# A change to a kernel

A Trainium2 kernel in raw Bass. Each change is traced through the code before it is run; then its result is given, and at the end why.

## The inputs

From the reference program:

~~~python
D_MODEL = 1024
BATCH = 1
SEQ = 256
DEPTH = 2
HEAD_DIM = 64
ROPE_THETA = 10000.0
NORM_EPS = 1e-6
NEG = -1e30
BRANCH_W = D_MODEL // 2
N_BRANCH = 4
NSA_HEADS = BRANCH_W // HEAD_DIM
NSA_KV = 2
NSA_R = NSA_HEADS // NSA_KV
CMP_LEN = 32
CMP_STRIDE = 16
CMP_HIDDEN = 256
SEL_LEN = 64
SEL_TOPK = 16
NSA_WINDOW = 512
SEL_Q_CHUNK = 32
FORCE_BONUS = 1e3
SWA_HEADS = BRANCH_W // HEAD_DIM
SWA_KV = 2
SWA_R = SWA_HEADS // SWA_KV
SWA_WINDOW = 128
Q_BLOCK = 128
CONV_CH = BRANCH_W
CONV_WIDTH = 31
POOL_CH = BRANCH_W
POOL_WINDOWS = (2, 4, 8, 16)
POOL_GROUPS = 4
POOL_GROUP_CH = POOL_CH // POOL_GROUPS
D_FF = ((8 * D_MODEL // 3) + 127) // 128 * 128
FFN_CONV_WIDTH = 3
IN_SIZES = (
    NSA_HEADS * HEAD_DIM,
    3 * 2 * NSA_KV * HEAD_DIM,
    3 * NSA_HEADS,
    SWA_HEADS * HEAD_DIM,
    2 * SWA_KV * HEAD_DIM,
    2 * CONV_CH,
    POOL_CH,
)
IN_COLS = sum(IN_SIZES)
DEPTH_2 = 1
CTX_LEN = 256
GRID_W = 64
SSD_HEADS = 16
SSD_HEAD_DIM = 64
SSD_GROUPS = 2
OFF_Z = 0
def setup_inputs(seed=0):
    out = dict(first_inputs(seed))
    for name, value in second_inputs(seed + 1).items():
        if name != "x":
            out[name + "_2"] = value
    return out
def setup_inputs(seed=0):
    import zlib
    import numpy as np
    out = dict(_drawn_inputs(seed))
    spreads = {}
    factors = {'swa_sinks': 4.641,
     'conv_b': 4.104,
     'conv_ln_b': 8.0,
     'ffn_conv_b': 4.75,
     'ctx_2': 8.0,
     'c_ctx_2': 7.734,
     'b_mod_2': 7.028,
     'conv_b_2': 8.0,
     'a_log_2': 3.998,
     'd_skip_2': 64.0,
     'ssd_norm_g_2': 28.351,
     'q_norm_g_2': 8.0,
     'k_norm_g_2': 8.0,
     'ln1_b_2': 2.768,
     'b_rg_2': 37.259,
     'b_re_2': 64.0,
     'ln2_b_2': 2.76}
    for name, (base, spread) in spreads.items():
        noise = np.random.default_rng([zlib.crc32(name.encode()), seed]).standard_normal(out[name].shape)
        drawn = base * np.exp(spread * noise) if base else spread * noise
        out[name] = jnp.asarray(drawn.astype(out[name].dtype))
    for name, factor in factors.items():
        out[name] = (out[name] * factor).astype(out[name].dtype)
    return out
~~~

## The kernel

This version passes the check below. Parts that the changes do not touch are left out, as marked.

~~~python
from contextlib import ExitStack
import numpy as np
import concourse.bass as bass
import concourse.mybir as mybir
F32 = mybir.dt.float32
F32R = mybir.dt.float32r
ALU = mybir.AluOpType
ACT = mybir.ActivationFunctionType
AX_X = mybir.AxisListType.X
P = 128
T = 256
TT = T // P
D = 1024
# ... lines 14 to 19 stand in the diff
EPS = 1e-6
SLOTS = 4
CH = 2048
DFF = 2816
FB = DFF // P
TAPS = 31
CMP_N = 15
N_LAYER_CHUNKS = 92
SPLITS = 3
HI_MIX, HI_FFN = 2, 4
AHEAD = 3
BLOCKS = 4
FFN_CHUNKS = FB + FB // 2
MODS = 6 * KD
MOD_STEPS = MODS // (4 * LAYERS)
def offsets(fields):
    at, out = 0, {}
    for name, width in fields:
        out[name] = (at, width)
        at += width
    return out, at
COLS, N_COLS = offsets([
    ("pos", 32), ("w2", 256), ("conv_w", 4 * TAPS), ("conv_b", 4),
    ("ln_g", 4), ("ln_b", 4), ("pool_w", 512), ("pool_s", 4), ("fw", 2 * FB * 3), ("fb", 2 * FB),
    ("w_ga", KD * 32),
])
ROWS, N_ROWS = offsets([("post_mix", D), ("pre_ffn", D), ("post_ffn", D), ("pre_mix", D), ("sinks", 8)])
CONST, N_CONST = offsets([
    ("ident", P), ("mhalf", 32), ("tri_u", P), ("tri_l", P), ("ones", P), ("full_causal", 2 * P), ("band", 2 * P),
# ... lines 49 to 52 left out
def constants():
# ... lines 54 to 60 left out
    put("ident", np.eye(P))
# ... lines 62 to 85 left out
class Jobs:
    def __init__(self, psum, filled, drained, region=REGION, ring=4):
        self.psum, self.filled, self.drained, self.region, self.ring = psum, filled, drained, region, ring
        self.jobs, self.turn, self.sum, self.next = {}, {}, {}, 0
    def plan(self, name, region=None, drains=1):
        if region is None:
            region, self.next = f"a{self.next % self.ring}", self.next + 1
        before, turn = self.sum.get(region, 0), self.turn.get(region, 0)
        self.jobs[name] = (region, turn + 1, before, before + drains)
        self.turn[region], self.sum[region] = turn + 1, before + drains
    def out(self, name):
        at, width = self.region[self.jobs[name][0]]
        return self.psum[:, at:at + width]
    def claim(self, pe, name):
        region, _, before, _ = self.jobs[name]
        if before:
            pe.wait_ge(self.drained[region], before)
    def fill(self, ins, name):
        ins.then_inc(self.filled[self.jobs[name][0]], 1)
    def wait_filled(self, eng, name):
        region, turn, _, _ = self.jobs[name]
# ... lines 107 to 109 left out
    def wait_drained(self, eng, name):
        region, _, _, after = self.jobs[name]
# ... lines 112 to 123 left out
ATT = [("slc", 0, 0, 384), ("win", 0, 1, 640), ("swa", 1, 2, 896)]
# ... lines 125 to 137 left out
FIRST_C, FIRST_BA, FIRST_BG, FIRST_GATE, FIRST_UP, FIRST_WO, FIRST_FFN, FIRST_DOWN = 8, 10, 12, 14, 30, 38, 42, 64
SPLIT_CHUNKS = [c for c, kind in enumerate(layer_chunks()) if kind == "split"]
HI_PLACE = [n % 2 for n in range(FIRST_FFN)] + [(2, 3, 0, 1)[k % 4] for k in range(FFN_CHUNKS - 4)] + [0, 1, 2, 3]
def plan_layer(jobs):
# ... lines 142 to 157 left out
    jobs.plan(("hidT", 0), "t", drains=2)
    jobs.plan("gaT")
    jobs.plan(("bg", 1))
    jobs.plan(("hidT", 1), "u", drains=2)
    for t in range(TT):
        jobs.plan(("rqT", t))
        jobs.plan(("rdT", t))
    jobs.before_rounds = {r: jobs.sum.get(r, 0) for r in ("a2", "a3")}
    for r, (a, t) in enumerate(ROUNDS):
        for g in range(2):
            jobs.plan(("S", r, g), ("s", "r")[g])
            if r:
                jobs.plan(("PT", r - 1, g), ("s", "r")[g])
    for g in range(2):
        jobs.plan(("PT", len(ROUNDS) - 1, g), ("s", "r")[g])
    for i in range(16):
        jobs.plan(("gate", i), ("a0", "a1")[i % 2])
        if i == 0:
            jobs.plan("kc", "a0", drains=3)
    for i in range(2):
        jobs.plan(("pool", i), ("t", "u")[i], drains=4)
    for t in range(TT):
        jobs.plan(("cs", t), ("u", "t")[t])
    jobs.plan("cpT", "u")
    for a, t in ROUNDS:
        if a >= 1:
            jobs.plan(("O", a, t), "u", drains=2)
    for i in range(MOD_STEPS // 2):
        jobs.plan(("mod", i), "t")
        jobs.plan(("modT", i), "t")
    for n in BRANCH_ORDER:
        for i in range(4):
            if (n, i) == CONV_BEFORE:
# ... lines 191 to 197 stand in the diff
            jobs.plan(("wo", c, t), ("s0", "s1", "t", "u")[2 * t + c])
    for t in range(TT):
        for c in range(2):
            jobs.plan(("hf", t, c))
    for j in range(FB):
        jobs.plan(("ffn", j))
    for i, r in zip(range(3, MOD_STEPS), ("s0", "s1", "t")):
        jobs.plan(("mod", i), r)
        jobs.plan(("modT", i), r)
# ... lines 207 to 215 stand in the diff
    drained = {r: sems(f"drained_{r}") for r in REGION}
    jobs = Jobs(psum, filled, drained)
    plan_layer(jobs)
    squares = sems("squares")
    rstd_ready = sems("rstd_ready")
    xg_ready = sems("xg_ready")
    normed_act, normed_dve = sems("normed_act"), sems("normed_dve")
    post_sq = sems("post_sq")
    kd_ready = sems("kd_ready")
    roped = sems("roped")
    flat_ready = sems("flat_ready")
    conv_done = sems("conv_done")
    stat_ready = sems("stat_ready")
    lnstd_ready = sems("lnstd_ready")
    pooled = sems("pooled")
    cmp_s = sems("cmp_s")
    cmp_e = sems("cmp_e")
    cmp_p = sems("cmp_p")
    weighed = sems("weighed")
    masked = sems("masked")
    exped = sems("exped")
    tail_sent = sems("tail_sent")
    gates_ready = sems("gates_ready")
    mixed = sems("mixed")
    ob_hi, ob_lo = sems("ob_hi"), sems("ob_lo")
    mix_hi, mix_lo = sems("mix_hi"), sems("mix_lo")
    hi_ready = sems("hi_ready")
    lo_dve = sems("lo_dve")
# ... lines 244 to 290 left out
    ident = K("ident")
# ... lines 292 to 317 left out
    def split_hi(act, n):
        before = user_before(n)
        if before is not None:
            c = SPLIT_CHUNKS[before[1]]
            act.wait_ge(used[c % SLOTS], before[0] * (N_LAYER_CHUNKS // SLOTS) + (c // SLOTS + 1))
        c = SPLIT_CHUNKS[n]
        act.wait_ge(landed[c % SLOTS], (l * (N_LAYER_CHUNKS // SLOTS) + (c // SLOTS + 1)) * 16)
        act.activation(hi_of(n), ring[:, c % SLOTS, :], ACT.Copy).then_inc(hi_ready, 1)
    def split_lo(eng, n):
        eng.wait_ge(hi_ready, n + 1)
        eng.tensor_tensor(low_of(n), ring[:, SPLIT_CHUNKS[n] % SLOTS, :], hi_of(n).bitcast(F32), ALU.subtract).then_inc(lo_dve, 1)
# ... lines 329 to 344 left out
    def tensor_program(pe):
        state = {"chunk": 0, "owed": None}
        def next_chunk():
            c = state["chunk"]
            state["chunk"] += 1
            pe.wait_ge(landed[c % SLOTS], (l * (N_LAYER_CHUNKS // SLOTS) + (c // SLOTS + 1)) * 16)
            return ring[:, c % SLOTS, :]
        def done_with(ins):
            ins.then_inc(used[(state["chunk"] - 1) % SLOTS], 1)
# ... lines 354 to 357 left out
        def release(name):
            assert state["owed"] is None
            state["owed"] = (state["chunk"] - 1) % SLOTS
        def transpose4(name, blocks):
            jobs.claim(pe, name)
            out = jobs.out(name)
            for i, b in enumerate(blocks):
                n = b.shape[1]
                mm = pe.transpose(out[0:n, i * P:(i + 1) * P], b, ident)
# ... lines 367 to 369 left out
        def mod_half(i, half):
# ... lines 371 to 373 left out
            chunk = next_chunk().rearrange("p (k n) -> p k n", k=4)
            for k in range(4):
                mm = pe.matmul(jobs.out(name)[32 * k:32 * k + 32, 0:512], mem["cvec"][:, 4 * half + k, :], chunk[:, k, :],
# ... lines 377 to 392 left out
        def next_split():
            n = split_at["n"]
            split_at["n"] += 1
            assert state["chunk"] == SPLIT_CHUNKS[n], (state, n)
            state["chunk"] += 1
            pe.wait_ge(lo_dve, n + 1)
            return hi_of(n), low_of(n)
        def keep_busy(n, name):
            jobs.claim(pe, name)
            for _ in range(n):
                pe.matmul(jobs.out(name)[:, 0:P], ident, ident, start=True, stop=True)
        def turn_normed(kind, turn, busy=0):
            keep_busy(busy, (kind, 0, 0))
# ... lines 406 to 467 left out
        def hid_half(kv, half):
            chunk = next_chunk().rearrange("p (l h) -> p l h", l=8)
# ... lines 470 to 472 left out
            for lp in range(8):
                mm = pe.matmul(jobs.out(("hid", kv))[32 * (lp % 4):32 * (lp % 4) + 32, 0:T], flat32[:, kv, 8 * half + lp, :],
                               chunk[:, lp, :], start=(half == 0 and lp < 4), stop=(half == 1 and lp >= 4))
# ... lines 476 to 540 left out
        def gate_chunks(n):
            for _ in range(n):
                i = gate_at["n"]
                if i < 16:
                    if i == PAD_GATE:
                        next_chunk()
                        pe.sem_inc(used[(state["chunk"] - 1) % SLOTS], 1)
# ... lines 548 to 556 left out
        def scores(r):
            a, t = ROUNDS[r]
            _, rq, rk, _ = ATT[a]
# ... lines 560 to 570 left out
        def turn_probs(r):
            a, t = ROUNDS[r]
            for g in range(2):
# ... lines 574 to 576 left out
                for kb in range(t + 1):
                    for j in range(4):
                        mm = pe.transpose(jobs.out(name)[:, (4 * kb + j) * P:(4 * kb + j + 1) * P], sc_of(r, g)[:, j, kb * P:(kb + 1) * P], ident)
# ... lines 580 to 596 left out
            for kb in range(t + 1):
                for g in range(2):
                    mm = pe.matmul(jobs.out(name)[64 * g:64 * g + 64, :], proj[:, kb, v + DH * g:v + DH * g + DH],
                                   pt[:, g, kb, :, :].rearrange("p j q -> p (j q)"), start=(a == 2 and kb == 0), stop=(a > 0 and kb == t),
                                   skip_group_check=True)
            if a > 0:
                jobs.fill(mm, name)
        for r, count in jobs.before_rounds.items():
            pe.wait_ge(drained[r], count)
        for r in range(len(ROUNDS) + 1):
            if r < len(ROUNDS):
                scores(r)
            gate_chunks(1)
            if r == 0:
                pool_mix()
                cmp_keys()
            if r == 1:
                cmp_out()
            if r >= 1:
                turn_probs(r - 1)
            gate_chunks(1)
            if r == 0:
                cmp_scores()
            if r >= 1:
                values(r - 1)
        gate_chunks(16)
        def conv_turns(n, i):
            if (n, i) == CONV_BEFORE:
# ... lines 625 to 632 stand in the diff
            for half in range(2):
                hi, lo = (part.rearrange("p (k n) -> p k n", k=4) for part in next_split())
                if half == 0:
                    if n == 1:
                        pe.wait_ge(ob_lo, TT)
                    for name in {0: [("O", 1, 0), ("O", 1, 1)], 3: [("O", 2, 0), ("O", 2, 1)], 2: [("pool", 0), ("pool", 1)],
                                 1: []}[n]:
                        jobs.wait_drained(pe, name)
                for i in range(2):
                    conv_turns(n, 2 * half + i)
                    name = ("up", n, 2 * half + i)
                    jobs.claim(pe, name)
                    for b in range(2):
                        out, fs = jobs.out(name)[:, b * T:(b + 1) * T], slice((2 * i + b) * P, (2 * i + b + 1) * P)
                        for k in range(4):
                            mm = pe.matmul(out, hi[:, k, fs], brS[n][:, 0, k, :], start=(k == 0), stop=False)
                            if k == 0:
                                carry(mm)
                            pe.matmul(out, hi[:, k, fs], brS[n][:, 1, k, :], start=False, stop=False)
                            mm = pe.matmul(out, lo[:, k, fs], brS[n][:, 0, k, :], start=False, stop=(k == 3))
                    jobs.fill(mm, name)
                release(name)
        for c in range(2):
            for half in range(2):
                hi, lo = (part.rearrange("p (k n) -> p k n", k=4) for part in next_split())
                for i in range(2):
                    pe.wait_ge(mix_lo, 2 * half + i + 1)
                for t in range(TT):
# ... lines 661 to 721 left out
        assert state["chunk"] == N_LAYER_CHUNKS and split_at["n"] == len(SPLIT_CHUNKS), (state, split_at)
        if l == LAYERS - 1:
            keep_busy(BUSY_END, ("down", 0, 0))
    def scalar_program(act, next_heads):
# ... lines 726 to 784 left out
        split_hi(act, FIRST_GATE)
# ... lines 786 to 790 left out
        split_hi(act, FIRST_GATE + 1)
# ... lines 792 to 800 left out
        def gate_out(n):
            for _ in range(n):
# ... lines 803 to 807 left out
        def gate_hi():
            split_hi(act, FIRST_GATE + gate_at["n"] + 1)
# ... lines 810 to 839 left out
        def gate_step(between=None):
# ... lines 841 to 845 left out
            if MOD_AFTER_GATE.get(done, (0, 0))[1] == 1:
# ... lines 847 to 854 left out
            if r >= 1:
                for g in range(2):
                    turned_out(r - 1, g)
            gate_step()
            if r == 0:
                cmp_exps()
            if r >= 1:
                out_copy(r - 1)
        def open_gates(n, blocks=4):
            g = gate_of[n][:, 0:blocks * 512]
            for i in range(blocks):
                jobs.wait_drained(act, ("gate", 4 * BRANCH_ORDER.index(n) + i))
            act.activation(g, g, ACT.Sigmoid).then_inc(gates_ready, 1)
        open_gates(BRANCH_ORDER[0])
        open_gates(BRANCH_ORDER[1])
        gate_out(1)
        gate_hi()
        open_gates(BRANCH_ORDER[2])
        gate_out(1)
        gate_hi()
        open_gates(BRANCH_ORDER[3], 2)
        for n in range(FIRST_UP + 2, FIRST_UP + 6):
            split_hi(act, n)
        for t in range(TT):
            jobs.wait_filled(act, ("obT", t))
            for b in range(4):
                jobs.drain(act.activation(acc[:, b, t * P:(t + 1) * P], jobs.out(("obT", t))[:, b * P:(b + 1) * P], ACT.Silu,
                                          scale=C("ln_g", b, b + 1), bias=C("ln_b", b, b + 1)), ("obT", t))
# ... lines 883 to 890 stand in the diff
            act.activation(mixS[:, 0, 2 * i:2 * i + 2, :], mixT[:, 2 * i:2 * i + 2, :], ACT.Copy).then_inc(mix_hi, 1)
        mix_high(0)
        mix_high(1)
        split_hi(act, FIRST_WO + 1)
        mix_high(2)
        mix_high(3)
        def post_square(kind, c, t):
            name = (kind, c, t)
            jobs.wait_filled(act, name)
            if c == 1:
                act.wait_ge(post_sq, (4 if kind == "down" else 0) + 2)
            act.activation(scratch_of[t], jobs.out(name), ACT.Square, accum_out=ss4[:, t, c:c + 1]).then_inc(post_sq, 1)
        for c in range(2):
            for n in range(FIRST_WO + 2 + 2 * c, FIRST_WO + 4 + 2 * c):
                split_hi(act, n)
            for t in range(TT):
                post_square("wo", c, t)
        squares_of(1)
        norm_first(1)
        load_rows(act, "post_ffn", D, R["post_ffn"], ffn_row_in)
        if next_heads:
            next_heads["load_pre"](act)
        high_parts("hf", hfT)
        split_hi(act, FIRST_FFN + 2)
        for j in range(FB + 1):
            if j < FB:
                jobs.wait_filled(act, ("ffn", j))
                if j >= 4:
# ... lines 919 to 928 left out
            if j < FB:
                if MOD_AFTER_FFN.get(j - 1, (0, 0))[1] == 1:
# ... lines 931 to 943 left out
    def vector_program(dve, next_heads):
# ... lines 945 to 1044 left out
        split_lo(dve, FIRST_GATE)
# ... lines 1046 to 1052 left out
        def conv_steps(n):
            for _ in range(n):
# ... lines 1055 to 1072 left out
        def pool_low():
            for i in range(2):
                region, _, before, _ = jobs.jobs[("pool", i)]
# ... lines 1076 to 1123 left out
                order.up(dve.tensor_tensor(d, d, sinkv[:, g, :], ALU.add))
                order.here(dve)
            order.up(dve.reciprocal(c, d))
            order.here(dve)
            if a < 2:
                order.up(dve.tensor_tensor(c, c, ga[:, t, 1 + a, :].rearrange("p (j g) -> p j g", g=2)[:, :, g], ALU.mult))
                order.here(dve)
            nk = (t + 1) * P
            s3 = sc_of(r, g)[:, :, 0:nk]
            dve.tensor_tensor(s3, s3, bc(c.unsqueeze(2), [P, 4, nk]), ALU.mult).then_inc(weighed, 1)
        def cmp_weigh():
            for t in range(TT):
                dve.wait_ge(cmp_e, t + 1)
                order.up(dve.tensor_reduce(cden[:, t, :], csc[:, t, :].rearrange("p (h n) -> p h n", h=8), AX_X, ALU.add))
                order.here(dve)
                order.up(dve.reciprocal(ccoef[:, t, :], cden[:, t, :]))
                order.here(dve)
                order.up(dve.scalar_tensor_tensor(out=ccoef[:, t, :], in0=ccoef[:, t, :], scalar=K("cmp_valid", t, t + 1),
                                                  in1=ga[:, t, 0, :], op0=ALU.mult, op1=ALU.mult))
                order.here(dve)
                s3 = csc[:, t, :].rearrange("p (h n) -> p h n", h=8)
                dve.tensor_tensor(s3, s3, bc(ccoef[:, t, :].unsqueeze(2), [P, 8, 16]), ALU.mult).then_inc(cmp_p, 1)
        def out_low(r):
            a, t = ROUNDS[r]
            if a > 0:
                region, _, before, _ = jobs.jobs[("O", a, t)]
                part = brS[(0, 0, 3)[a]][:, :, :, t * P:(t + 1) * P]
                dve.wait_ge(drained[region], before + 1)
# ... lines 1152 to 1157 stand in the diff
            if 2 * r - 1 in TURN_AFTER_GATE:
# ... lines 1159 to 1165 stand in the diff
            if r >= 2:
                out_low(r - 2)
            if r < len(ROUNDS):
                weigh(r, 0)
                weigh(r, 1)
            split_lo(dve, FIRST_GATE + 2 * r + 2)
            if 2 * r in TURN_AFTER_GATE:
                mod_in(TURN_AFTER_GATE[2 * r])
            if r == 0:
                cmp_mask()
            conv_steps(CONV_STEPS[r])
        split_lo(dve, FIRST_GATE + 15)
        out_low(len(ROUNDS) - 1)
        conv_steps(8)
        split_lo(dve, FIRST_UP)
        conv_steps(6)
        split_lo(dve, FIRST_UP + 1)
        def conv_norm():
            for t in range(TT):
                jobs.wait_filled(dve, ("convT", t))
                order.up(dve.bn_stats(stats[:, t, :], jobs.out(("convT", t))))
                order.here(dve)
                dve.bn_aggr(mv[:, t, :], stats[:, t, :]).then_inc(stat_ready, 1)
            for t in range(TT):
                dve.wait_ge(lnstd_ready, t + 1)
                jobs.drain(dve.tensor_scalar(ln_tm[:, t, :], jobs.out(("convT", t)), mv[:, t, 0:1], lnstd[:, t:t + 1],
                                             ALU.subtract, ALU.mult), ("convT", t))
        def mix_low(i):
            dve.wait_ge(mix_hi, i + 1)
            dve.tensor_tensor(mixS[:, 1, 2 * i:2 * i + 2, :], mixT[:, 2 * i:2 * i + 2, :], mixS[:, 0, 2 * i:2 * i + 2, :].bitcast(F32),
                              ALU.subtract).then_inc(mix_lo, 1)
        k = 0
        for bi, n in enumerate(BRANCH_ORDER):
            dve.wait_ge(gates_ready, bi + 1)
            for i in range(4):
                name = ("up", n, i)
                jobs.wait_filled(dve, name)
                g2 = gate_of[n][:, i * 512:(i + 1) * 512]
                if n == BRANCH_ORDER[-1] and i >= 2:
                    jobs.wait_drained(dve, ("gate", 12 + i))
                if bi == 0:
                    dst = mixT[:, 2 * i:2 * i + 2, :].rearrange("p b t -> p (b t)")
                else:
                    if k >= 2:
                        dve.wait_ge(mixed, k - 1)
                    dst = tmp[:, k % 2, :]
                    k += 1
                jobs.drain(dve.tensor_tensor(dst, jobs.out(name), g2, ALU.mult), name)
                if (n, i + 1) == CONV_BEFORE:
                    conv_norm()
                conv_steps(4)
                if i % 2 == 1:
                    chunk = 2 * bi + i // 2
                    if chunk == 4:
                        for t in range(TT):
                            dve.wait_ge(ob_hi, t + 1)
# ... lines 1222 to 1228 stand in the diff
                        mix_low(1)
        mix_low(2)
        mix_low(3)
        split_lo(dve, FIRST_WO + 1)
        def post_gain(kind, c, t):
            name = (kind, c, t)
            dve.wait_ge(post_sq, (4 if kind == "down" else 0) + 2 * c + t + 1)
            cs = slice(c * 512, (c + 1) * 512)
            jobs.drain(dve.tensor_tensor(tm[:, t, cs], jobs.out(name), R["post_mix" if kind == "wo" else "post_ffn"][:, cs], ALU.mult), name)
        def residual(kind, first):
            for t in range(TT):
                post_gain(kind, 1, t)
                for c in range(2):
                    jobs.wait_drained(dve, (kind, c, t))
                dve.wait_ge(rstd_ready, first + t)
                dve.scalar_tensor_tensor(out=x[:, t, :], in0=tm[:, t, :], scalar=rstd[:, 2 + t:3 + t], in1=x[:, t, :],
                                         op0=ALU.mult, op1=ALU.add).then_inc(x_ready, 1)
        dve.wait_ge(mix_rows_in, 16)
        for c in range(2):
            for n in range(FIRST_WO + 2 + 2 * c, FIRST_WO + 4 + 2 * c):
                split_lo(dve, n)
            if c == 0:
                for t in range(TT):
                    post_gain("wo", c, t)
        residual("wo", 3)
        gains(1)
        norm_second(1)
        low_parts("hf", 1, hfT)
# ... lines 1257 to 1286 left out
    def gpsimd_program(pool):
# ... lines 1288 to 1299 left out
                pool.wait_ge(post_sq, 4 * turn + 3 + t)
                chain(pool.tensor_tensor(msq[:, t:t + 1], ss4[:, t, 0:1], ss4[:, t, 1:2], ALU.add))
                chain(pool.tensor_scalar(msq[:, t:t + 1], msq[:, t:t + 1], 1.0 / D, EPS, ALU.mult, ALU.add))
                pool.tensor_tensor(rstd[:, 2 + t:3 + t], msq[:, t:t + 1], K("mhalf", 0, 1), ALU.pow).then_inc(rstd_ready, 1)
                pool.wait_ge(rstd_ready, 4 * turn + 2 + t + 1)
        pool.wait_ge(turner_in, 16)
        pre_roots(0)
        pool.wait_ge(cols_in, 16)
        for t in range(TT):
            jobs.wait_drained(pool, ("cd", t))
        pool.memset(flat32[:, :, :, 2 * CMP_N:32], 0.0).then_inc(flat_ready, 1)
        pool.wait_ge(flat_ready, 1)
        for m in range(4):
            kv = m // 2
            for par in range(2):
                src = cdT[64 * par:64 * par + 64, m, :].rearrange("p (n r) -> p n r", r=16)
                for half in range(2):
                    s = src[:, half:half + CMP_N, :].rearrange("p n (l r) -> p l n r", r=2)[:, :, :, par]
                    ps = C("pos", 16 * kv + 8 * half, 16 * kv + 8 * half + 8)[64 * par:64 * par + 64, :]
                    ins = pool.tensor_tensor(flat[64 * par:64 * par + 64, kv, 8 * half:8 * half + 8, m % 2, :], s,
                                             bc(ps.unsqueeze(2), [64, 8, CMP_N]), ALU.add)
                    if half == 1:
                        ins.then_inc(flat_ready, 1)
                    else:
                        order.up(ins)
            order.here(pool)
        def conv_roots():
            for t in range(TT):
                pool.wait_ge(stat_ready, t + 1)
# ... lines 1329 to 1338 stand in the diff
                dst = mixT[:, 2 * i:2 * i + 2, :].rearrange("p b t -> p (b t)")
                pool.tensor_tensor(dst, dst, tmp[:, k % 2, :], ALU.add).then_inc(mixed, 1)
                k += 1
        post_roots(0)
        pre_roots(1)
        for j in range(FB):
            u = hq[j % 2][:, (j // 2 % 2) * 512:(j // 2 % 2) * 512 + 512]
            pool.wait_ge(gelued, j + 1)
            if j:
                pool.wait_ge(f_ready, j)
            pool.tensor_tensor(f32, u[:, 0:T], u[:, T:2 * T], ALU.mult).then_inc(f_part, 1)
            pool.wait_ge(f_part, 2 * j + 1)
            pool.tensor_copy(fT[:, 0, j, :], f32).then_inc(f_part, 1)
            pool.wait_ge(f_part, 2 * j + 2)
            pool.tensor_tensor(fT[:, 1, j, :], f32, fT[:, 0, j, :].bitcast(F32), ALU.subtract).then_inc(f_ready, 1)
        post_roots(1)
    return dict(sync=sync_program, tensor=tensor_program, scalar=scalar_program, vector=vector_program, gpsimd=gpsimd_program,
                heads=dict(load_pre=load_pre, load_cols=load_cols, highs=highs_head, lows=lows_head), x_ready=x_ready, post_sq=post_sq)
HEADS = 16
DX = 12
SEQ_TILES = 4
ALPHA = 2.0 ** 0.25
LN_EPS = 1e-5
EXPERTS = 16
EXPERT_STEP = 4
N_BLOCK2_CHUNKS = 2 + 6 + 4 + 4 + 8
COLS2, N_COLS2 = offsets([("conv_w", 5 * DX), ("conv_b", DX), ("ssd_g", 8), ("ln1_g", 8), ("ln1_b", 8), ("w_dt", KD * 32), ("w_r", KD * 32)])
ROWS2, N_ROWS2 = offsets([("ln1_g", D), ("ln1_b", D), ("ln2_g", D), ("ln2_b", D), ("dtb", 32), ("alog", 32), ("qn", DH), ("kn", DH),
                          ("br", 20), ("skip", 16)])
# ... lines 1368 to 1378 left out
UNITS = [(t, g, quad) for t in range(TT) for g in range(2) for quad in range(2)]
# ... lines 1380 to 1382 left out
def plan_block2(jobs):
# ... lines 1384 to 1412 left out
    for n, (t, g, quad) in enumerate(UNITS):
        for d in range(2):
            jobs.plan(("aq", t, g, quad, d))
        if n > TURN_UNIT:
            jobs.plan(("qT", *divmod(n - TURN_UNIT - 1, 2)))
        if quad == 1:
            jobs.plan(("yd", t, g), "a3")
            for d in range(2):
                jobs.plan(("yo", t, g, d), ("t", "u")[d])
    for n, (t, b) in enumerate(PAIRS):
# ... lines 1423 to 1425 left out
        if b % 4 == 0:
            jobs.plan(("O", t, b // 4), ("a3", "a2")[b // 4], drains=2)
# ... lines 1428 to 1451 left out
MOE_ORDER = [("G", 0), ("U", 0), ("G", 1), ("U", 1), ("G", 2), ("D", 0), ("U", 2), ("D", 1), ("G", 3), ("U", 3), ("D", 2), ("D", 3)]
def block2(nc, mem, ring, ring_low, landed, used, wts, psum, sems, cols_dram, rows_dram, ctx_dram, out_dram):
# ... lines 1454 to 1456 left out
    jobs = Jobs(psum, filled, drained, region, ring=3)
# ... lines 1458 to 1520 left out
    dtr, dt, dtA, tmp_a, tmp_b = (small(128).rearrange("p (i h) -> p i h", i=4) for _ in range(5))
# ... lines 1522 to 1541 left out
    r8a, r8b, es, pe_, oh1, oh2, pm, wgt = (small2(8).rearrange("p (t g) -> p t g", t=2) for _ in range(8))
# ... lines 1543 to 1556 left out
    ident = K("ident")
# ... lines 1558 to 1560 left out
    def wait_expert(eng, step, part, e, what):
        r = expert_regions(e)["GU".index(part)]
        _, turn, free, done = jobs.jobs[(part, e)]
# ... lines 1564 to 1570 left out
    def split_hi(act, step, n):
        c = first_moe + n
        act.wait_ge(used[(c - SPLITS) % SLOTS], step * turns + ((c - SPLITS) // SLOTS + 1))
        act.wait_ge(landed[c % SLOTS], step * (turns * 16) + (c // SLOTS + 1) * 16)
        act.activation(split[:, n % SPLITS, 0, :], ring[:, c % SLOTS, :], ACT.Copy).then_inc(hi_ready, 1)
    def split_lo(dve, step, n):
        dve.wait_ge(hi_ready, step * len(MOE_ORDER) + (n + 1))
        dve.tensor_tensor(split[:, n % SPLITS, 1, :], ring[:, (first_moe + n) % SLOTS, :], split[:, n % SPLITS, 0, :].bitcast(F32),
                          ALU.subtract).then_inc(lo_ready, 1)
# ... lines 1580 to 1600 left out
    with nc.Block() as block:
        @block.sync
        def _(sp):
# ... lines 1604 to 1614 left out
        def _(pe):
            state = {"chunk": first, "owed": None}
            def next_chunk():
                c = state["chunk"]
                state["chunk"] += 1
# ... lines 1620 to 1625 left out
            def done_with(ins):
                ins.then_inc(used[(state["chunk"] - 1) % SLOTS], 1)
            def owe():
                assert state["owed"] is None
                state["owed"] = (state["chunk"] - 1) % SLOTS
            def transpose4(name, blocks, step=P):
                jobs.claim(pe, name)
                out = jobs.out(name)
                for i, b in enumerate(blocks):
                    mm = pe.transpose(out[0:b.shape[1], i * step:i * step + P], b, ident)
# ... lines 1636 to 1655 left out
            def next_parts():
                n = state["chunk"] - first
                state["chunk"] += 1
# ... lines 1659 to 1680 left out
            def tokens(kind, tiles, names, halves=(0, 1)):
                for half in halves:
                    chunk = next_chunk().rearrange("p (k n) -> p k n", k=4)
                    for tile, name in zip(tiles, names):
                        if half == 0:
                            jobs.claim(pe, name)
                        for k in range(4):
                            mm = pe.matmul(jobs.out(name), hT[:, 4 * half + k, tile * P:(tile + 1) * P], chunk[:, k, :],
# ... lines 1689 to 1733 left out
                    owe()
            pe.wait_ge(dt_ready, 1)
            jobs.claim(pe, "cum")
            for i in range(SEQ_TILES):
                out = jobs.out("cum")[:, 64 * i:64 * i + 64]
                mm = pe.matmul(out[:, 0:16], K("tri_u"), dtA[:, i, 0:16], start=True, stop=True)
                carry(mm)
                pe.matmul(out[:, 16:32], K("tri_l"), dtA[:, i, 16:32], start=True, stop=True)
                mm = pe.matmul(out[:, 32:64], K("ones"), dtA[:, i, :], start=True, stop=True)
            jobs.fill(mm, "cum")
            jobs.wait_drained(pe, "cum")
            jobs.claim(pe, "aT")
            for strip in range(2):
                for t in range(TT):
                    mm = pe.matmul(jobs.out("aT")[32 * strip:32 * strip + 32, t * P:(t + 1) * P], acs[:, 2 + t, 0:32], ident, start=True, stop=True)
            jobs.fill(mm, "aT")
            pe.wait_ge(xbc_ready, DX)
            for i in range(SEQ_TILES):
                for half in range(2):
                    transpose4(("xsT", i, half), [xbc_xs[:, 4 * half + b, i * P:(i + 1) * P] for b in range(4)])
                transpose4(("bT", i), [bcf[:, g, i * P:(i + 1) * P] for g in range(2)])
            tokens("z", (2, 3), [("z", 0, t) for t in range(TT)])
            pe.wait_ge(qk_ready, 3)
            for b in range(2):
                transpose4(("kT", b), [kv[:, i, b * P:(b + 1) * P] for i in range(SEQ_TILES)])
            for t in range(TT):
                jobs.claim(pe, ("cb", t))
                for g in range(2):
# ... lines 1762 to 1768 stand in the diff
                    jobs.claim(pe, ("st", n, g))
                    jobs.fill(pe.matmul(jobs.out(("st", n, g)), bt[:, i, g * P:(g + 1) * P], wx[:, n % 2, g * 512:(g + 1) * 512],
                                        start=True, stop=True), ("st", n, g))
            jobs.wait_drained(pe, "aT")
            def spread(t, g, quad):
                for d in range(2):
                    jobs.claim(pe, ("aq", t, g, quad, d))
                for h in range(4):
                    for d in range(2):
                        name, head, rows = ("aq", t, g, quad, d), 16 * d + 8 * g + 4 * quad + h, slice(32 * d, 32 * d + 32)
                        mm = pe.matmul(jobs.out(name)[:, h * P:(h + 1) * P], bc(ident[rows, 32 * d + head:32 * d + head + 1], [32, P]), aT[rows, t, :],
                                       start=True, stop=True)
                        if h == d == 0:
                            carry(mm)
                        if h == 3:
                            jobs.fill(mm, name)
# ... lines 1785 to 1794 stand in the diff
                    jobs.wait_drained(pe, ("qT", t, b // 4))
                for g in range(2):
                    jobs.claim(pe, ("S", n, g))
                for g in range(2):
                    jobs.fill(pe.matmul(jobs.out(("S", n, g)), qT[64 * g:64 * g + 64, b, t * P:(t + 1) * P], kT[64 * g:64 * g + 64, b // 4, :],
                                        start=True, stop=True), ("S", n, g))
# ... lines 1801 to 1806 stand in the diff
                    tokens("z", (2, 3), [("z", 1, t) for t in range(TT)], halves=(n,))
                if n > TURN_UNIT:
                    turn_queries(*divmod(n - TURN_UNIT - 1, 2))
                if n >= 2:
                    keep_busy(BUSY_UNIT, ("yd", t, g) if quad == 0 else ("yo", t, g, 0))
                if n == len(UNITS) - 1:
                    for b in range(2):
                        jobs.wait_drained(pe, ("kT", b))
                    head_scores(0)
                    head_scores(1)
                pe.wait_ge(m_ready, 2 * n + 2)
                if quad == 0:
                    jobs.claim(pe, ("yd", t, g))
                for h in range(4):
                    for d in range(2):
                        mm = pe.matmul(jobs.out(("yd", t, g))[:, (4 * quad + h) * DH:(4 * quad + h + 1) * DH],
                                       m[:, (2 * n + d) % 4, h * P:(h + 1) * P],
                                       xdt[:, 2 * t + d, (8 * g + 4 * quad + h) * DH:(8 * g + 4 * quad + h + 1) * DH],
                                       start=(d == 0), stop=(d == 1))
                if quad == 0:
                    mm.then_inc(m_used, 1)
                else:
                    jobs.fill(mm, ("yd", t, g))
                    pe.wait_ge(h_ready, 12)
                    for d in range(2):
                        jobs.claim(pe, ("yo", t, g, d))
                        mm = pe.matmul(jobs.out(("yo", t, g, d)), bcf[:, 2 + g, (2 + t) * P:(3 + t) * P],
                                       H[:, 2 * d + t, g * 512:(g + 1) * 512], start=True, stop=True)
                        jobs.fill(mm, ("yo", t, g, d))
# ... lines 1836 to 1902 left out
            out_products(6, hi6, lo6, 1, 1).then_inc(used[(state["chunk"] - 2) % SLOTS], 1)
# ... lines 1904 to 1906 left out
            pe.sem_inc(used[(state["chunk"] - 1) % SLOTS], 1)
            for t in range(TT):
                keep_busy(BUSY_NORM[t], ("hf", 0, t))
# ... lines 1910 to 1912 left out
            keep_busy(BUSY_NORM[2], "routeS")
# ... lines 1914 to 1938 left out
            def expert_out(step, n):
                _, e = MOE_ORDER[n]
# ... lines 1941 to 1957 left out
            def experts(step):
                for n, (part, e) in enumerate(MOE_ORDER):
# ... lines 1960 to 1965 left out
                    if isinstance(step, int):
                        weights_of_tokens(COMB_AFTER.get(n, ()))
# ... lines 1968 to 1973 left out
            def weights_of_tokens(pairs):
                for i in pairs:
                    jobs.wait_drained(pe, "combT")
                    jobs.claim(pe, ("combB", i))
                    for e in range(2):
                        mm = pe.matmul(jobs.out(("combB", i))[:, e * T:(e + 1) * T], bc(ident[0:16, 2 * i + e:2 * i + e + 1], [16, P]),
# ... lines 1980 to 1989 left out
        def _(act):
# ... lines 1991 to 2062 left out
            for n in range(len(UNITS)):
# ... lines 2064 to 2196 left out
        def _(dve):
# ... lines 2198 to 2350 left out
            def decay_diffs(n):
                t, g, quad = UNITS[n]
                for d in range(2):
                    name = ("aq", t, g, quad, d)
                    if 2 * n + d >= 4:
                        if UNITS[n - 2][2] == 0:
                            dve.wait_ge(m_used, (n - 2) // 2 + 1)
                        else:
                            jobs.wait_filled(dve, ("yd", *UNITS[n - 2][:2]))
# ... lines 2360 to 2370 left out
            def gather_y(t, g):
# ... lines 2372 to 2374 left out
                name = ("yd", t, g)
# ... lines 2376 to 2383 left out
            def add_y(t, g):
                yy = y[:, t, g * 512:(g + 1) * 512]
                jobs.wait_drained(dve, ("yd", t, g))
# ... lines 2387 to 2399 left out
            for n in range(len(UNITS)):
                decay_diffs(n)
                if n >= 1 and UNITS[n - 1][2] == 1:
                    gather_y(*UNITS[n - 1][:2])
                    add_y(*UNITS[n - 1][:2])
                    if UNITS[n - 1][1] == 1:
                        gate_y(UNITS[n - 1][0])
            top(0)
            top(1)
            def weighted_low(t, h):
                region_, _, before, _ = jobs.jobs[("O", t, h)]
# ... lines 2411 to 2413 left out
            for n in range(len(PAIRS)):
# ... lines 2415 to 2423 left out
                if n == 0:
                    gather_y(*UNITS[-1][:2])
                if n + 2 < len(PAIRS):
                    top(n + 2)
                if n == 1:
                    add_y(*UNITS[-1][:2])
                if n == 2:
                    gate_y(UNITS[-1][0])
# ... lines 2432 to 2451 left out
            for v, block in enumerate((16, 40)):
                for b in range(8):
                    ins = dve.tensor_scalar(wx[:, v, b * P:(b + 1) * P], ident, modT[:, block + b, 0:1], None, ALU.mult)
# ... lines 2455 to 2636 left out
        def _(pool):
# ... lines 2638 to 2663 left out
            for n, (t, g, quad) in enumerate(UNITS):
# ... lines 2665 to 2692 left out
def build_program(nc, x_in, ctx_in, cond, weights, cols, rows, cols2, rows2, const, out):
    with ExitStack() as ctx:
# ... lines 2695 to 2708 left out
        with ExitStack() as first:
# ... lines 2710 to 2731 left out
            for l in range(LAYERS):
# ... lines 2733 to 2740 left out
                layers.append(layer_block(nc, l, mem1, ring, ring_low, landed, used, weights, psum,
                                          lambda name, l=l: sems(f"{name}_{l}"), cols, rows, turner_in, placed, wait_x, wait_scratch))
            heads = [layer["heads"] for layer in layers[1:]] + [None]
            with nc.Block() as block:
                @block.sync
                def _(sp):
# ... lines 2747 to 2752 left out
                def _(act):
# ... lines 2754 to 2758 left out
                def _(pool):
# ... lines 2760 to 2765 left out
            with nc.Block() as block:
                @block.sync
                def _(sp):
# ... lines 2769 to 2775 left out
                def _(pe):
# ... lines 2777 to 2779 left out
                def _(act):
# ... lines 2781 to 2783 left out
                def _(dve):
# ... lines 2785 to 2787 left out
                def _(pool):
# ... lines 2789 to 2822 left out
def layer_inputs(l, i):
# ... lines 2824 to 2859 left out
    packed = np.concatenate([fields[name].reshape(P, width) for name, (_, width) in COLS.items()], 1)
    row = np.concatenate([i["norm_mix_post"][l], i["norm_ffn_pre"][l], i["norm_ffn_post"][l], i["norm_mix_pre"][l], pairs(i["swa_sinks"][l], 1)])
    return np.concatenate([c.reshape(-1, P, CH) for c in chunks]), packed, row[None, :]
def block2_inputs(i):
# ... lines 2864 to 2885 left out
    packed = np.concatenate([fields[name].reshape(P, width) for name, (_, width) in COLS2.items()], 1)
# ... lines 2887 to 2908 left out
~~~

## The check

Each version is built for the chip and then run in the instruction-level simulator with its race detector on. The run must end, and the outputs must be finite and agree with the reference within bounds. A version can fail by a data race, a semaphore race, a deadlock, NaN or inf, wrong values, a read of memory that it has not written, or a refusal by the build. The simulator fills memory that was never written with NaN and refuses most reads of bytes that still belong to an earlier tile. The race detector takes semaphore waits and drains, with what follows from them, as order. Queue order serves between TensorE's matmuls and transposes, except in the row-tile case below; on another engine it does not order a compute instruction's write after an earlier compute instruction's read, whatever the distance. It also counts as data races, when nothing orders them, two engines on one PSUM bank and 32-partition quadrant, reads included; two matmuls from different row tiles of one tiling mode into one bank and quadrant; and two Pool instructions in which different Q7 cores both read or both write the same 16 partitions, the cores being counted from each operand's start partition. A wait on an engine's compute instruction covers its earlier compute instructions. Most reads of SBUF or PSUM bytes last written under another tensor's name are refused, padding included.

## Change 1, to the kernel above

~~~diff
--- before.py
+++ after.py
@@ -14,6 +14,7 @@
 KD = D // P
 LAYERS = 2
 BUSY_TURN, BUSY_END, BUSY_NORM, BUSY_UNIT = (25, 31), 13, (8, 11, 7), 6
+BUSY_STATE, BUSY_SPREAD = (0, 8, 0, 5, 0, 2), 8
 DH = 64
 BR = 512
 NEG = -1e30
@@ -191,7 +192,8 @@
                 for t in range(TT):
                     jobs.plan(("convT", t))
             if (n, i) in OB_BEFORE:
-                jobs.plan(("obT", OB_BEFORE[(n, i)]), drains=4)
+                for t in OB_BEFORE[(n, i)]:
+                    jobs.plan(("obT", t), drains=4)
             jobs.plan(("up", n, i))
     for c in range(2):
         for t in range(TT):
@@ -207,9 +209,10 @@
     for c in range(2):
         for t in range(TT):
             jobs.plan(("down", c, t), ("s0", "s1", "t", "u")[2 * t + c])
-CONV_BEFORE = (0, 2)
-OB_BEFORE = {(3, 0): 0, (3, 1): 1}
-CONV_STEPS = (4, 18, 16, 10, 10, 12, 20)
+CONV_BEFORE = (0, 3)
+OB_BEFORE = {(3, 1): (0, 1)}
+CONV_STEPS = (4, 12, 22, 10, 10, 12, 20)
+LOW_AHEAD = 2
 BRANCH_ORDER = (2, 0, 3, 1)
 def layer_block(nc, l, mem, ring, ring_low, landed, used, wts, psum, sems, cols_dram, rows_dram, turner_in, placed, wait_x, wait_scratch):
     filled = {r: sems(f"filled_{r}") for r in REGION}
@@ -625,8 +628,7 @@
                 for t in range(TT):
                     pe.wait_ge(conv_done, 4 * TAPS)
                     transpose4(("convT", t), [acc[:, b, t * P:(t + 1) * P] for b in range(4)])
-            if (n, i) in OB_BEFORE:
-                t = OB_BEFORE[(n, i)]
+            for t in OB_BEFORE.get((n, i), ()):
                 jobs.wait_drained(pe, ("convT", t))
                 transpose4(("obT", t), [ln_tm[:, t, b * P:(b + 1) * P] for b in range(4)])
         for bi, n in enumerate(BRANCH_ORDER):
@@ -883,8 +885,10 @@
             jobs.wait_drained(act, ("obT", t))
             jobs.wait_drained(act, ("up", BRANCH_ORDER[0], 3))
             act.activation(brS[1][:, 0, :, t * P:(t + 1) * P], acc[:, :, t * P:(t + 1) * P], ACT.Copy).then_inc(ob_hi, 1)
+            if t == 0:
+                split_hi(act, FIRST_UP + 6)
         load_rows(act, "post_mix", 2 * D, mem["rows_mix"][:, :, :].rearrange("p i c -> p (i c)"), mix_rows_in)
-        for n in range(FIRST_UP + 6, FIRST_WO + 1):
+        for n in range(FIRST_UP + 7, FIRST_WO + 1):
             split_hi(act, n)
         def mix_high(i):
             act.wait_ge(mixed, 9 + i)
@@ -1152,6 +1156,8 @@
                 jobs.drain(dve.tensor_tensor(part[:, 1, :, :], jobs.out(("O", a, t)).rearrange("p (m t) -> p m t", m=4),
                                              part[:, 0, :, :].bitcast(F32), ALU.subtract), ("O", a, t))
         for r in range(len(ROUNDS) + 1):
+            if r == LOW_AHEAD:
+                split_lo(dve, FIRST_GATE + 2 * r + 1)
             if r < len(ROUNDS):
                 mask(r, 0)
                 mask(r, 1)
@@ -1159,7 +1165,8 @@
                 mod_in(TURN_AFTER_GATE[2 * r - 1])
             if r == 1:
                 cmp_weigh()
-            split_lo(dve, FIRST_GATE + 2 * r + 1)
+            if r != LOW_AHEAD:
+                split_lo(dve, FIRST_GATE + 2 * r + 1)
             if r == 0:
                 pool_low()
                 cmp_blocks()
@@ -1222,7 +1229,9 @@
                             part = brS[1][:, :, :, t * P:(t + 1) * P]
                             dve.tensor_tensor(part[:, 1, :, :], acc[:, :, t * P:(t + 1) * P], part[:, 0, :, :].bitcast(F32),
                                               ALU.subtract).then_inc(ob_lo, 1)
-                    if chunk < 7:
+                            if t == 0:
+                                split_lo(dve, FIRST_UP + 6)
+                    elif chunk < 7:
                         split_lo(dve, FIRST_UP + chunk + 2)
                     if chunk == 6:
                         mix_low(0)
@@ -1329,10 +1338,11 @@
                 chain(pool.tensor_scalar(msq[:, 2:3], mv[:, t, 1:2], 1.0, EPS, ALU.mult, ALU.add))
                 pool.tensor_tensor(lnstd[:, t:t + 1], msq[:, 2:3], K("mhalf", 0, 1), ALU.pow).then_inc(lnstd_ready, 1)
                 pool.wait_ge(lnstd_ready, t + 1)
-        conv_roots()
         k = 0
         for n in BRANCH_ORDER[1:]:
             for i in range(4):
+                if (n, i + 1) == CONV_BEFORE:
+                    conv_roots()
                 jobs.wait_drained(pool, ("up", n, i))
                 if k >= 4:
                     pool.wait_ge(mixed, k - 3)
@@ -1762,7 +1772,12 @@
                     mm = pe.matmul(jobs.out(("cb", t))[:, g * P:(g + 1) * P], bcf[:, g, (2 + t) * P:(3 + t) * P],
                                    bcf[:, 2 + g, (2 + t) * P:(3 + t) * P], start=True, stop=True)
                 jobs.fill(mm, ("cb", t))
+            def keep_busy(n, name):
+                jobs.claim(pe, name)
+                for _ in range(n):
+                    pe.matmul(jobs.out(name)[:, 0:P], ident, ident, start=True, stop=True)
             for n, (i, d) in enumerate(STATES):
+                keep_busy(BUSY_STATE[n], ("aq", *UNITS[0], 0))
                 pe.wait_ge(xw_ready, n + 1)
                 jobs.wait_drained(pe, ("bT", i))
                 for g in range(2):
@@ -1785,10 +1800,6 @@
             def turn_queries(t, h):
                 pe.wait_ge(qk_ready, 1 + t)
                 transpose4(("qT", t, h), [q[:, t, (4 * h + b) * P:(4 * h + b + 1) * P] for b in range(4)])
-            def keep_busy(n, name):
-                jobs.claim(pe, name)
-                for _ in range(n):
-                    pe.matmul(jobs.out(name)[:, 0:P], ident, ident, start=True, stop=True)
             def head_scores(n):
                 t, b = PAIRS[n]
                 if b % 4 == 0:
@@ -1801,6 +1812,8 @@
             pe.wait_ge(xdt_ready, 4)
             spread(*UNITS[0])
             for n, (t, g, quad) in enumerate(UNITS):
+                if n == 0:
+                    keep_busy(BUSY_SPREAD, ("yd", t, g))
                 if n + 1 < len(UNITS):
                     spread(*UNITS[n + 1])
                 if n in (0, 1):
~~~

### Trace

1. Hunks in order.
 - Constants `BUSY_STATE`, `BUSY_SPREAD`.
 - `plan_layer`: `OB_BEFORE` values become tuples, so two `obT` jobs can precede one `up`.
 - `CONV_BEFORE` (0,2)→(0,3); both `obT` before `up(3,1)`; `CONV_STEPS` redistributed; `LOW_AHEAD = 2`.
 - PE `conv_turns` loops over the tuple.
 - ACT: `split_hi(FIRST_UP + 6)` moves between the two `ob_hi` copies; the later range starts at +7.
 - DVE: at r=2 `split_lo(FIRST_GATE + 5)` moves before the masks.
 - DVE: `split_lo(FIRST_UP + 6)` moves between the two `ob_lo` writes; `if chunk < 7` becomes `elif`.
 - Pool: `conv_roots()` moves into the mix loop.
 - Block 2 PE: `keep_busy` defined earlier; used before each state on region `aq(U0, d=0)` and once at n=0 on `yd`.

2. Ring plan against PE issue. In plan order, calling the slots w,x,y,z: `up(0,0)` w, `up(0,1)` x, `up(0,2)` y, `convT0` z, `convT1` w, `up(0,3)` x, `up(3,0)` y, `obT0` z, `obT1` w, `up(3,1)` x, `up(3,2)` y, `up(3,3)` z, `up(1,0)` w. PE runs `conv_turns` just before each `claim` of `up`, so issue order equals plan order. The total of ring jobs is unchanged, so later slots do not move.

3. Is the convolution finished when PE turns it? `CONV_STEPS` sums to 4+12+22+10+10+12+20 = 90, as did 4+18+16+10+10+12+20. With 8+6 it is 104, and `conv_steps(4)` after each of five `up` drains gives 124 = `4 * TAPS`, reached after `up(0,0)`. PE waits `conv_done` before `up(0,3)`; DVE reaches that count without needing `convT`. Closed.

4. Does the moved `conv_norm` meet the moved `conv_roots`? DVE calls `conv_norm` when `(n, i + 1) == CONV_BEFORE`, at (0,2) after its drain. That drain has k=2 and waits `mixed` ≥ 1. Pool at (0,0) and (0,1) waits only for those drains and adds, so `mixed` reaches 2. At i=2 Pool enters `conv_roots`, waiting `stat_ready` 1 and 2, which DVE gives from `convT` without any `mixed` wait. Pool returns `lnstd_ready`, and DVE's `tensor_scalar` follows. Left before the loop, `conv_roots` would have starved that `mixed` wait; the move resolves it. The statistics are read after their own semaphore. Closed.

5. Can PE fill both `convT`? `convT0` claims z, last `up(2,3)`, drained in branch 2. `convT1` claims w, drained at `up(0,0)`. `up(0,3)` claims x, drained at `up(0,1)`. None depends on `conv_norm`. Then `up(3,0)` claims y, drained at `up(0,2)` before `conv_norm`. The `obT` pair waits on the drains of `convT0` and `convT1`, done inside `conv_norm`. Closed.

6. ACT's early split. After t=0 ACT issues split 36. `HI_PLACE` alternates 0/1 below `FIRST_FFN`, so place 0 was last used by split 34, which serves `up(3,0)` and `up(3,1)`. Its `used` is carried no later than the first matmul of `up(3,2)`. That needs `lo_dve` for split 35, given at chunk 3, and y drained by `up(3,0)`. DVE passes `up(3,0)` without waiting for `ob_hi`. PE had issued `obT1` before `up(3,1)`, its slot being freed by `convT1`. So the split is reached, and ACT then does t=1. No cycle.

7. DVE at chunk 4: waits `ob_hi` 1, writes the low half, runs `split_lo(36)` on `hi_ready` 37, then waits `ob_hi` 2. ACT produces exactly that order. Split 36 is emitted once on each side: ACT's range is now 37, 38, and `elif chunk < 7` gives 37 at chunk 5 and 38 at chunk 6, so counts stay in index order. `up(3,3)` claims z, freed by four `obT0` drains made before split 36. PE's wait for `ob_lo` 2 sits before `up(1,0)`, after split 36. Closed.

8. Buffers in that hunk: ACT overwrites `acc` columns of t=0 with Silu while `acc` was PE's `convT` source. `obT0` filled follows both `convT` sets in PE's queue, so ACT's wait covers those reads. The `brS[1]` low halves remain behind `ob_hi`. Closed.

9. r=2 `split_lo(5)` before `mask(2)`: does split 5 on ACT need mask 2? ACT issues split `FIRST_GATE + gate_at + 1` after a gate is out; split 5 comes after gate 3, PE's second gate in trip r=1. PE gate 3 needs `lo_dve` of split 3, given at DVE r=1, and `turn_probs(0)`, weighed at r=0. The release of split 3 is carried at the latest on gate 4, after `scores(2)`, which needs PT of round 0 drained and split 4, given at DVE r=1. Those are not products of `mask(2)`. Order stays 4, 5, 6. `mod_in(TURN_AFTER_GATE[3])`, if present, now follows split 5; its map and parts of ACT's loop are left out, so that dependence cannot be checked fully. No visible line makes it a cycle.

10. Block 2, `keep_busy(BUSY_STATE[n], ("aq", *UNITS[0], 0))`. The name expands to `("aq", 0, 0, 0, 0)`, which `plan_block2` creates. `BUSY_STATE` has six entries, and `h_ready` 12 over two groups suits six states. `claim` runs even for zero matmuls and waits all drains planned earlier in that ring region. Would a later `st` job be among them? If so PE blocks at n=0. The plan lines for `st` are left out, so their region is unknown; the printed lines show no conflict, but this is the open point.

11. Do the dummy writes damage `aq`? They are full 128-row matmuls with `start=True`, overwritten by `spread`, whose matmuls also start. No reader is signalled in between. `spread` for d=0 uses rows 0:32, which lie inside the full array. The Trainium skill states MATMULs start and complete in program order, and its row-tile hazard concerns different row tiles of one tiling mode; a 128-row and a 32-row matmul are not that. The d=1 tile writes another slot. Closed on what is stated.

12. `keep_busy(BUSY_SPREAD, ("yd", t, g))` at n=0 claims `a3`. The original claim for `yd(0,0)` also came in trip n=0, only after `spread(U1)` and half of z. Since z part 1 ends in trip 1, it cannot be planned ahead of `yd(0,0)` in `a3`. The yd matmuls then overwrite with `start=True`. `ident` is long loaded, and the moved function uses only names already defined.

13. Weighing: the layer changes close with matching orders of plan, claims and counts. No new numerical operation reaches an output, as the dummy matmuls are overwritten. The riskiest new access is the early claim of `aq` before the states, which would deadlock only if `st` shares that slot; no printed line shows it. The riskiest traced dependency, ACT's split 36 between the `ob` copies, is closed by `up(3,2)` needing only `up(3,0)` and split 35. The forecast is a pass.

Verdict before the run: it passes the check (chance of passing: 80 in 100).

### Result

The version passed the check.

## Why change 1 passed

A near version deadlocked:

~~~text
DeadlockException: Deadlock detected!
simulate(): machine quiescent with 49 timeline(s) still parked — deadlock:
  core 0 I-11275: parked on SemWait { wait: SyncWait { sync_type: semaphore, id: 145, ant_name: Some("stat_ready_0"), wait_mode: sem_ge_imm, wait_value: Some(1), wait_reg: None }, receive_overhead_ns: 35 }
  core 0 I-16586: parked on SemWait { wait: SyncWait { sync_type: semaphore, id: 104, ant_name: Some("used_0"), wait_mode: sem_ge_reg, wait_value: None, wait_reg: Some("SP_tmp_99") }, receive_overhead_ns: 0 }
[cut]
~~~

From that version to this one:

~~~diff
--- before.py
+++ after.py
@@ -1339,8 +1339,9 @@
                 pool.tensor_tensor(lnstd[:, t:t + 1], msq[:, 2:3], K("mhalf", 0, 1), ALU.pow).then_inc(lnstd_ready, 1)
                 pool.wait_ge(lnstd_ready, t + 1)
-        conv_roots()
         k = 0
         for n in BRANCH_ORDER[1:]:
             for i in range(4):
+                if (n, i + 1) == CONV_BEFORE:
+                    conv_roots()
                 jobs.wait_drained(pool, ("up", n, i))
                 if k >= 4:
~~~

The place most likely to break is the new position of `conv_norm`. With `CONV_BEFORE = (0, 3)` DVE calls it after draining `up(0,2)`. Two earlier drains of branch 0 run at k=0 and k=1 without a wait for `mixed`; the third has k=2 and meets `dve.wait_ge(mixed, k - 1)`, so it needs `mixed` ≥ 1. Only Pool's loop raises `mixed`.

In the near version `conv_roots()` stands before that loop. Pool then waits for `stat_ready` ≥ 1, which `conv_norm` gives, while DVE waits for Pool's first add: a cycle. The message shows the wait on `stat_ready_0` for value 1, likely Pool's. The `mixed` wait is not in the printed part, so the pair is read from the code. SP's wait on `used_0` is likely downstream.

Here `if (n, i + 1) == CONV_BEFORE:` puts `conv_roots()` at (0,2). Pool has then added (0,0) and (0,1), so `mixed` is 2 and DVE passes. `conv_norm` meets no further `mixed` wait before it returns.

The kernel before the change had `CONV_BEFORE = (0, 2)`: `conv_norm` followed the drain at k=1, ahead of every `mixed` wait, so the early call was safe. The deciding rule, that a wait must not stand before the increments its own producer needs, comes from the code.

On a chip. No chip run of this version is shown, and a pass in the simulator leaves that open.

The trace in hindsight. The forecast was right. Step 4 decided it: it found the k=2 wait for `mixed` ≥ 1, Pool's two adds before `conv_roots`, and that the call "before the loop" would have starved DVE. The near version's run bears this out.



Steps 9 and 10 rested partly on left-out lines: the map `TURN_AFTER_GATE` with parts of ACT's loop, and the plan of the `st` jobs. Step 10 also inferred six states from `h_ready` 12. Steps 3 and 6 relied on the unprinted bodies of `conv_steps` and `carry`. The pass settles, for the simulator, that neither the moved `split_lo` order nor the early `aq` claim deadlocks.

To carry over. When a pipeline stage moves later in one engine's loop, list the waits that engine now passes before reaching it, and check that the partner engine supplies them before it blocks on that stage's result.
